# A change to a kernel

A Trainium2 kernel in raw Bass. Each change is traced through the code before it is run; then its result is given, and at the end why.

## The inputs

From the reference program:

~~~python
D_MODEL = 2048
BATCH = 1
SEQ = 512
DEPTH = 1
HEAD_DIM = D_MODEL // 16
A_HEADS = 6
A_KV_HEADS = 2
A_GROUP = A_HEADS // A_KV_HEADS
A_WINDOW = 128
B_HEADS = 6
B_PATTERNS = ((128, 1), (512, 4), (2048, 16))
M_HEADS = 4
MEM_LEN = 256
BLOCK = 128
REL_BUCKETS = 32
REL_MAX_EXACT = 16
REL_MAX_DISTANCE = 2048
D_FF = 5632
CONV_WIDTH = 3
EPS = 1e-6
NEG = -1e30
A_Q = A_HEADS * HEAD_DIM
A_KV = A_KV_HEADS * HEAD_DIM
B_W = B_HEADS * HEAD_DIM
M_W = M_HEADS * HEAD_DIM
MIX_WIDTH = A_Q + B_W + M_W
IN_COLS = A_Q + 2 * A_KV + 3 * B_W + M_W
REL_HEADS = A_HEADS + B_HEADS
kernel_name = "hybrid_swa_sink_dilated_mem_convffn"
_drawn_inputs = setup_inputs
def setup_inputs(seed: int = 0) -> dict:
    key = jax.random.key(seed)
    ks = jax.random.split(key, 20)
    f32 = jnp.float32
    def nrm(k, shape, scale):
        return jax.random.normal(k, shape, f32) * scale
    def gain(k, shape):
        return 1.0 + 0.05 * jax.random.normal(k, shape, f32)
    return {
        "x": nrm(ks[0], (BATCH, SEQ, D_MODEL), 1.0),
        "mem": nrm(ks[1], (BATCH, MEM_LEN, D_MODEL), 1.0),
        "rel_bias": nrm(ks[2], (REL_BUCKETS, REL_HEADS), 0.2),
        "g_mix_pre": gain(ks[3], (DEPTH, D_MODEL)),
        "w_in": nrm(ks[4], (DEPTH, D_MODEL, IN_COLS), D_MODEL ** -0.5),
        "a_sinks": nrm(ks[5], (DEPTH, A_HEADS), 0.5),
        "g_mem": gain(ks[6], (DEPTH, D_MODEL)),
        "w_mem_kv": nrm(ks[7], (DEPTH, D_MODEL, 2 * M_W), D_MODEL ** -0.5),
        "g_out": gain(ks[8], (DEPTH, MIX_WIDTH)),
        "w_out": nrm(ks[9], (DEPTH, MIX_WIDTH, D_MODEL), MIX_WIDTH ** -0.5),
        "g_mix_post": gain(ks[10], (DEPTH, D_MODEL)),
        "g_ffn_pre": gain(ks[11], (DEPTH, D_MODEL)),
        "w_up": nrm(ks[12], (DEPTH, D_MODEL, 2 * D_FF), D_MODEL ** -0.5),
        "conv_w": nrm(ks[13], (DEPTH, CONV_WIDTH, 2 * D_FF), CONV_WIDTH ** -0.5),
        "conv_b": nrm(ks[14], (DEPTH, 2 * D_FF), 0.01),
        "w_down": nrm(ks[15], (DEPTH, D_FF, D_MODEL), D_FF ** -0.5),
        "g_ffn_post": gain(ks[16], (DEPTH, D_MODEL)),
    }
def setup_inputs(seed=0):
    import zlib
    import numpy as np
    out = dict(_drawn_inputs(seed))
    spreads = {}
    factors = {'a_sinks': 8.0, 'conv_b': 6.922}
    for name, (base, spread) in spreads.items():
        noise = np.random.default_rng([zlib.crc32(name.encode()), seed]).standard_normal(out[name].shape)
        drawn = base * np.exp(spread * noise) if base else spread * noise
        out[name] = __import__('jax').numpy.asarray(drawn.astype(out[name].dtype))
    for name, factor in factors.items():
        out[name] = (out[name] * factor).astype(out[name].dtype)
    return out
~~~

## The kernel

This version passes the check below. Parts that the changes do not touch are left out, as marked.

~~~python
import math
from contextlib import ExitStack
import numpy as np
import concourse.bass as bass
from concourse import mybir
F32 = mybir.dt.float32
F32R = mybir.dt.float32r
BF16 = mybir.dt.bfloat16
ACT = mybir.ActivationFunctionType
ALU = mybir.AluOpType
AX = mybir.AxisListType
P = 128
D = 2048
S = 512
MEM = 256
HD = 128
TT = S // P
KT = D // P
MT = MEM // P
A_HEADS, A_KV, B_HEADS, M_HEADS = 6, 2, 6, 4
# ... lines 21 to 32 left out
FT = FF // P
# ... lines 34 to 39 left out
BLK = 512
UNIT = 2048
QTR = UNIT // 4
RLEN = 640
# ... lines 44 to 50 left out
U_OUT = U_M + 4
U_SPLIT = U_OUT + 8
U_FFN = U_SPLIT + 16
QK = KT // 2
HALF_S = S // 2
CHUNKS = FT // 2
N_PROD = 7
HPS = 2 * N_PROD
PAIRED = range(3, CHUNKS - 1)
# ... lines 60 to 67 left out
N_RING = N_DOWN - 4
P1, P2, P6, P5, P7, P3, P4 = range(N_PROD)
FROM_B11, FROM_B21, FROM_T2, FROM_T1, FROM_T3, FROM_B22, FROM_T4 = range(N_PROD)
OP_A11, OP_A12, OP_S2, OP_S1, OP_S3, OP_S4, OP_A22 = range(N_PROD)
LEFT_OF = {P1: OP_A11, P2: OP_A12, P6: OP_S2, P5: OP_S1, P7: OP_S3, P3: OP_S4, P4: OP_A22}
LEFT_COUNT = (2, 4, 6, 7, 8, 9, 10)
EARLY = [(c, p, f) for c, p in ((0, P1), (0, P2), (1, P2), (1, P1)) for f in range(2)]
SEQ = EARLY + [(c, p, f) for c in range(CHUNKS) for p in range(N_PROD) for f in range(2)
# ... lines 76 to 78 left out
SNAP_OF = (P1, P6, P5, P3)
# ... lines 80 to 115 left out
ITEMS = left_items()
# ... lines 117 to 125 left out
def load_window(i):
    last = stage_before(i)
    return max(ITEMS[i][0] - 7, H_DOWN - 7 if last is None else ITEMS[last][0] + 1)
# ... lines 129 to 185 left out
def norm_slots():
    out = {}
    for group, first, stride in (("A", 4 * (U_B + 8) + 1, 2), ("B", 4 * (U_M + 2) + 2, 1),
                                 ("M", SLOT_NORM_M, 0)):
        for i in range(TT + 1):
            out.setdefault(first + i * stride, []).append((group, i if i < TT else None))
    return out
NORM_AT = norm_slots()
NORM = {"A": (NB_A, SQ_X, 0, A_HEADS, N_A), "B": (NB_B, SQ_A, A_HEADS, B_HEADS, N_A + N_B),
# ... lines 195 to 200 left out
def out_unit(u):
    v = u - U_SPLIT
# ... lines 203 to 220 left out
def completions():
# ... lines 222 to 229 left out
    for first, chunks in ((U_V, 2), (U_KA, 0), (U_OUT, 2)):
        for c in range(chunks):
            for _ in range(3):
                before_last()
            out.append(("unit", first + 4 * c + 4))
        for u in range(U_KA, U_OUT, 2) if first == U_KA else ():
            before_last()
            out.append(("unit", u + 2))
    for i in range(4):
        before_last()
        out.append(("unit", U_SPLIT + 4 * i + 4))
# ... lines 241 to 257 left out
def bias_tables():
    dist = (S - 1) - np.arange(RLEN)
# ... lines 260 to 275 left out
def build(nc, x, mem, rel_bias, g_mix_pre, w_in, a_sinks, g_mem, w_mem_kv, g_out, w_out,
# ... lines 277 to 288 left out
    with ExitStack() as ctx:
        def sb(name, shape, dt=F32):
            return ctx.enter_context(nc.sbuf_tensor(name, shape, dt))
        def overlay(*parts):
            with ExitStack() as place:
                return [place.enter_context(nc.sbuf_tensor(n, s, d)) for n, s, d in parts]
# ... lines 295 to 300 left out
        (junk32,) = overlay(("junk32", [P, S], F32))
        junk = sb("junk", [P, D], BF16)
        neg_max = sb("neg_max", [P, N_TASKS])
        den = sb("den", [P, N_TASKS])
        rden = sb("rden", [P, N_TASKS])
        sinks = sb("sinks", [P, A_HEADS])
        ssq = sb("ssq", [P, 64])
        ssq_y = sb("ssq_y", [P, TT])
        mean0 = sb("mean0", [P, TT])
        mean_sq = sb("mean_sq", [P, N_BATCH, TT])
        root = sb("root", [P, N_BATCH, TT])
        rstd = sb("rstd", [P, N_BATCH, TT])
        raw = sb("raw", [P, 2, UNIT])
        w_hi = sb("w_hi", [P, 2, UNIT], F32R)
# ... lines 315 to 326 stand in the diff
        (mem_tok, hot, rel, stage, gain_stage, rsum) = overlay(
# ... lines 328 to 343 stand in the diff
        *quarters, snaps = overlay(*[(f"q{i}", [P, QK, 2 * P], F32) for i in range(4)],
                                   ("snaps", [P, 3, 2, HALF_S], F32))
        (_, g_row) = overlay(gap("skip_q", 24), ("g_row", [P, D], F32))
        (f0, _, d_snap) = overlay(("f0", [P, TT, 2, BLK], F32), gap("skip_raw", 16), ("d_snap", [P, 1536], F32R))
        strip_b = sb("strip_b", [P, B_HEADS, S])
        strip_a = sb("strip_a", [P, A_HEADS, 2 * P])
        k_a = sb("k_a", [P, A_KV, S])
        mk_t = sb("mk_t", [P, M_HEADS, MEM])
        mv = sb("mv", [P, MT, M_W])
        probs = sb("probs", [P, 2, S + 4])
        probs_t = sb("probs_t", [P, 2, S])
        x_tok = tokens[:, :].rearrange("p (t d) -> p t d", t=TT)
        v_tok = tokens[:, 0:TT * 1024].rearrange("p (t d) -> p t d", t=TT)
# ... lines 357 to 364 stand in the diff
        hp_raw = raw[:, :, :].rearrange("p s (h n) -> p (s h) n", h=2)
        ring = [ctx.enter_context(nc.psum_tensor(f"ring{i}", [P, BLK], F32)) for i in range(4)]
        side = [ctx.enter_context(nc.psum_tensor(f"side{i}", [P, BLK], F32)) for i in range(4)]
        score_ps, turn_ps, value_ps = side[0:2], side[2], side[3]
        reversed_bias = nc.dram_tensor("reversed_bias", [A_HEADS + B_HEADS, RLEN], F32)
        copies = nc.dram_tensor("copies", [A_HEADS + B_HEADS, P, RLEN], F32)
        x1_d = nc.dram_tensor("x1_d", [TT, P, D], F32)
        sa_d = nc.dram_tensor("sa_d", [N_PAIRS, P, SA_OPS, HALF_S], F32)
        t3_d = nc.dram_tensor("t3_d", [2, N_PAIRS, P, BLK], F32)
        sb_d = nc.dram_tensor("sb_d", [N_PAIRS, P, SB_OPS, HALF_S], F32)
        raw_in = [sem(f"raw_in{i}") for i in range(2)]
        mem_in, x_in = [sem(f"mem_in{i}") for i in range(3)], [sem(f"x_in{t}") for t in range(TT)]
        gain_mem_in = sem("gain_mem_in")
        gain_in, bias_in, conv_in, sinks_in = sem("gain_in"), sem("bias_in"), sem("conv_in"), sem("sinks_in")
# ... lines 379 to 383 left out
        x1_out = [sem(f"x1_out{t}") for t in range(TT)]
# ... lines 385 to 392 left out
        hi_done, lo_done, unit_used = sem("hi_done"), sem("lo_done"), sem("unit_used")
# ... lines 394 to 410 left out
        hp_hi_done, hp_lo_done, hp_used = sem("hp_hi_done"), sem("hp_lo_done"), sem("hp_used")
# ... lines 412 to 428 left out
        def wait_complete(eng, n):
            what, value = COMPLETE[n]
            eng.wait_ge(acc_ready if what == "acc" else unit_used, value)
# ... lines 432 to 463 left out
        def bank_width(c):
            return S if c in PAIRED else HALF_S
# ... lines 466 to 515 left out
        def half_at(e):
            if e >= N_RING:
                first = 2 * BLK * (e - N_RING)
                return [late[:, at:at + BLK] for at in (first, first + BLK)]
            return [w[:, e % 4, 0:half_width(e)] for w in (hp_hi, hp_lo)]
        region = {"hi": act_hi[:, :, :].rearrange("p k n -> p (k n)"),
                  "lo": act_lo[:, :, :].rearrange("p k n -> p (k n)"),
# ... lines 523 to 531 left out
        def left_op(kind, p, op, m):
            slot = p % SA_SLOTS if kind == "A" else p % SB_SLOTS
            cols = slice(op * HALF_S + m * P, op * HALF_S + (m + 1) * P)
            return [x[:, cols] for x in left_at(kind, slot)]
        def stage_at(i):
# ... lines 537 to 540 left out
            elif where < 8:
                at = (u_gate, u_val, c_gate, c_val)[where - 4][:, :, :].rearrange("p f n -> p (f n)")[:, 0:n]
# ... lines 543 to 561 left out
        def _(sp):
            def rows(w, first, count, cols):
                return w[first:first + count * P, cols].rearrange("(k p) n -> p k n", p=P)
            def strips(u):
# ... lines 566 to 576 left out
                if 0 <= h < A_HEADS + B_HEADS:
                    if h == 0:
                        sp.wait_ge(copied, 16 * (A_HEADS + B_HEADS))
                    dst, near = (strip_a[:, h, :], 2 * P) if h < A_HEADS else (strip_b[:, h - A_HEADS, :], S)
                    src = bass.AP(tensor=copies, offset=h * P * RLEN + S - near + P - 1,
# ... lines 582 to 638 left out
            def spill_x1(t):
                sp.wait_ge(x1_ready, 2 * t + 2)
                sp.dma_start(x1_d[t], resid[:, t, :]).then_inc(x1_out[t], 16)
            for u in range(U_OUT, U_FFN):
                c, kk, _ = out_unit(u)
# ... lines 644 to 648 left out
                if u == U_FFN - 2:
# ... lines 650 to 655 left out
            sp.wait_ge(x1_out[0], 16)
            sp.wait_ge(h_scaled, 1)
            load_early(0, "22", 0)
            sp.wait_ge(x1_out[1], 16)
            sp.wait_ge(h_scaled, 2)
            load_early(1, "21", 1)
            sp.wait_ge(lo_done, 4 * (U_FFN - 1))
            load_b("22", 0, b22_at)
            sp.wait_ge(lo_done, 4 * U_FFN)
# ... lines 665 to 669 left out
            def spill(c):
                for f in range(2):
                    sp.wait_ge(prod_done, 2 * c + f + 1)
                    if f == 0:
                        sp.dma_start(sa_d[c][:, 0, :], c_val[:, 0, 0:HALF_S]).then_inc(a_out[0], 16)
                    else:
                        sp.dma_start(sb_d[c][:, 1:3, :], c_val[:, 1, :].rearrange("p (o n) -> p o n", o=2)
                                     ).then_inc(a_out[1], 16)
            def spill_sums(c):
                sp.wait_ge(left_sum, 4 * c + 4)
                gate = [c_gate[:, f, :].rearrange("p (o n) -> p o n", o=2) for f in range(2)]
                sp.dma_start(sa_d[c][:, 1:3, :], gate[1]).then_inc(s_out[0], 16)
                sp.dma_start(sa_d[c][:, 3, :], c_gate[:, 0, HALF_S:S]).then_inc(s_out[1], 16)
                sp.dma_start(sb_d[c][:, 0, :], c_gate[:, 0, 0:HALF_S]).then_inc(s_out[2], 16)
# ... lines 684 to 704 left out
            def load_item(i):
                _, kind, p, _, _, where = ITEMS[i]
                last = stage_before(i)
                if last is not None:
                    sp.wait_ge(a_lo_done, last + 1)
                elif where < 4:
                    sp.wait_ge(*t_ready(CHUNKS - 1, "T4"))
                    sp.wait_ge(hp_lo_done, place(CHUNKS - 1, P5, 1) + 1)
# ... lines 713 to 729 left out
            for c in range(CHUNKS):
                more = c + 1 < CHUNKS
                if more:
                    sp.wait_ge(hp_lo_done, place(c, P5, 1) + 1)
                    load_b("21", c + 1, b21_at(c + 1))
                    sp.wait_ge(hp_lo_done, place(c, P7, 1) + 1)
                    load_b("12", c + 1, b12_at)
                else:
                    sp.wait_ge(*t_ready(c - 1, "T4"))
                    load_down(0)
                    sp.wait_ge(hp_lo_done, place(c, P7, 1) + 1)
# ... lines 741 to 746 left out
                if more:
                    sp.wait_ge(hp_lo_done, place(c, P3, 1) + 1)
                    load_b("22", c + 1, b22_at)
                    if c == 0:
                        sp.wait_ge(hp_lo_done, place(c, P4, 1) + 1)
# ... lines 752 to 754 left out
                else:
# ... lines 756 to 758 left out
                    sp.wait_ge(hp_lo_done, place(c, P3, 1) + 1)
                    load_down(2)
                    sp.wait_ge(hp_lo_done, place(c, P4, 1) + 1)
# ... lines 762 to 765 left out
            for w in range(first_load, H_DOWN + N_DOWN - 8):
# ... lines 767 to 770 left out
                if e % 2 == 0 and 4 <= e // 2 < N_STEP:
                    sp.wait_ge(hp_lo_done, H_DOWN + e - 6)
# ... lines 773 to 780 left out
                for w_back, rows_back in ((b1 + 2 * 6 + 1, (0, 1)), (b1 + 2 * 11 + 1, (2, 3))):
                    if w == w_back:
                        sp.wait_ge(hp_used, w + 1)
                        for t in rows_back:
                            sp.wait_ge(x1_out[t], 16)
# ... lines 786 to 804 left out
        def _(pool):
# ... lines 806 to 809 left out
            for c in range(PAIRED[0], CHUNKS):
                pool.wait_ge(hp_lo_done, place(c, P1, 1) + 1)
# ... lines 812 to 818 left out
                pool.wait_ge(hp_lo_done, place(c, P6, 1) + 1)
# ... lines 820 to 823 left out
        def _(act):
# ... lines 825 to 832 left out
            def split_hi(u, r):
                s = u % 2
                if r == 0:
                    act.wait_ge(raw_in[s], raw_count(u))
                    if u >= 2:
                        act.wait_ge(unit_used, u - 1)
# ... lines 839 to 862 left out
            def exponentials(n):
                kind, h, b = TASKS[n]
                _, nk = key_blocks(kind, b)
# ... lines 866 to 874 left out
            def copy_probs(n):
                kind, h, b = TASKS[n]
                _, nk = key_blocks(kind, b)
# ... lines 878 to 887 left out
            def group_norm(group, t):
                batch, n, head0, heads, stored = NORM[group]
                if t == 0:
                    act.wait_ge(o_stored, stored)
                if t is None:
                    take_root(batch)
                else:
                    square(resid[:, t, head0 * HD:(head0 + heads) * HD], heads * HD, n + t)
# ... lines 896 to 898 left out
            def x1_square(t, half):
                act.wait_ge(x1_ready, 2 * t + half + 1)
                square(resid[:, t, half * D // 2:(half + 1) * D // 2], D // 2, yx_square("x", t, half))
            def scale_h(t, cols):
                b = yx_batch("x", t)
                act.wait_ge(rstd_ready, b + 1)
                act.activation(x_tok[:, t, cols], resid[:, t, cols], ACT.Copy,
                               scale=rstd[:, b, 0:1]).then_inc(h_scaled_act, 1)
            def h_from_psum(half, pair):
                m = 8 * half + TURN_H[half].index(pair)
                act.wait_ge(h_turned, m + 1)
                for k in (2 * pair, 2 * pair + 1):
                    act.activation(x_tok[:, 2 * half:2 * half + 2, k * P:(k + 1) * P],
                                   side[m % 4][:, k % 2 * HALF_S:(k % 2 + 1) * HALF_S]
                                   .rearrange("p (t n) -> p t n", t=2),
                                   ACT.Copy, scale=gains[:, 3, k:k + 1]).then_inc(h_ready, 1)
            def left_to_hi(dst, src):
                act.activation(dst, src, ACT.Copy).then_inc(left_hi, 1)
            def h_to_hi(op, batch):
                k0 = QK * (op == OP_A12) + 4 * batch
                if op == OP_A11:
# ... lines 920 to 926 stand in the diff
                if (v, r) in ((4, 0), (4, 1)):
                    y_square(2, r)
                if (v, r) in ((8, 0), (8, 2)):
                    y_square(3, r // 2)
                    take_root(yx_batch("y", r // 2), 1)
                if v == 9 and r in (1, 2):
                    x1_square(0, r - 1)
                if (v, r) == (10, 0):
                    take_root(yx_batch("x", 0), 1)
                if v == 10 and r in (1, 2):
                    x1_square(1, r - 1)
                if (v, r) == (11, 0):
                    take_root(yx_batch("x", 1), 1)
                if v == 12 and r < 2:
                    y_square(2, 2 + r)
                if (v, r) == (12, 3):
                    for pair in range(4):
# ... lines 944 to 949 stand in the diff
                    h_to_hi(OP_A12, 1)
            act.wait_ge(gains_turned, 1)
            act.activation(gains[:, 0, :], side[3][:, 0:KT], ACT.Copy).then_inc(gains_ready, 1)
            act.wait_ge(gains_ready, 1)
            for k in range(4):
                turn_to_hi(TURN_MEM + k, m_hi[:, k, :], gains[:, 0, k:k + 1])
            for r in range(4):
                split_hi(0, r)
            for u in range(U_FFN - 1):
                for r in range(4):
                    split_hi(u + 1, r)
                    if u < U_MEM + 3 and r < 2:
                        for k in range(4 * (u + 1) + 2 * r, 4 * (u + 1) + 2 * r + 2):
                            turn_to_hi(TURN_MEM + k, m_hi[:, k, :], gains[:, 0, k:k + 1])
                    if (u, r) in SQUARE_AT:
# ... lines 965 to 987 left out
                    if 0 <= k < KT:
                        turn_to_hi(TURN_X + k, act_hi[:, k, :], gains[:, 1, k:k + 1])
# ... lines 990 to 994 left out
                    if k is not None:
                        turn_to_hi(TURN_O + k, act_hi[:, k, :], gains[:, 2, k:k + 1])
                    if U_OUT <= u < U_SPLIT and (u - U_OUT) % 4 == 3:
                        y_square((u - U_OUT) // 4, r)
                    if u >= U_SPLIT:
                        split_step(u - U_SPLIT, r)
                if u == U_OUT - 1:
                    copy_acc(N_ACC1 - 1)
                    for k in (3,):
                        turn_to_hi(TURN_O + k, act_hi[:, k, :], gains[:, 2, k:k + 1])
                if u == U_OUT + 2:
                    for k in range(12, KT):
                        turn_to_hi(TURN_O + k, act_hi[:, k, :], gains[:, 2, k:k + 1])
                    act.dma_start(g_row[:, :], g_mix_post.to_broadcast([P, D])).then_inc(g_in, 16)
                    act.dma_start(resid[:, :, :], x_d).then_inc(x_again, 16)
            def hp_to_hi(h):
                c, p, _ = SEQ[h]
                if h < 4:
                    act.wait_ge(unit_used, U_FFN - 1 + h // 2)
# ... lines 1014 to 1025 left out
                act.activation(hp_hi[:, h % 4, :].rearrange("p (k n) -> p k n", n=P), hp_source(h),
# ... lines 1027 to 1035 left out
            def item_to_hi(i):
                _, kind, _, slot, free, _ = ITEMS[i]
# ... lines 1038 to 1043 left out
            def keep(n, what, m):
                act.wait_ge(a_lo_done, (N_A0_ITEMS, N_F1_ITEMS)[n])
                bank = {"12": bank_x, "21": bank_y, "11": bank_v}[what]
                act.activation(f_at(n, m, what), bank[m][:, :], ACT.Copy).then_inc(f_kept, 1)
# ... lines 1048 to 1072 left out
            def begin_conv(c, val, f):
# ... lines 1074 to 1095 left out
                act.activation((c_gate, c_val)[val][:, f, :], (u_gate, u_val)[val][:, f, :], ACT.Identity,
                               bias=conv[:, 3, col:col + 1], scale=conv[:, 2, col:col + 1]).then_inc(conv_begun, 1)
            def gelu(c, f):
                act.wait_ge(tapped, 4 * c + f + 1)
                act.activation(c_gate[:, f, :], c_gate[:, f, :], ACT.Gelu_apprx_tanh).then_inc(gelu_done, 1)
            def snap_paired(c, i, f):
                first = c == PAIRED[0]
                if i == 0:
                    if first:
# ... lines 1105 to 1108 left out
                elif i == 1:
                    if not first:
# ... lines 1111 to 1121 left out
                else:
                    act.wait_ge(tapped, 4 * (c - 1) + 3 + f)
                    act.activation(u_val[:, f, 0:HALF_S], x_bank(c, f)[:, HALF_S:S], ACT.Copy).then_inc(snap_done, 1)
            def snap(c, i, f):
# ... lines 1126 to 1133 left out
                else:
                    if c > 0:
                        act.wait_ge(tapped, 4 * (c - 1) + 3 + f)
                    else:
                        act.wait_ge(left_lo, LEFT_COUNT[-1])
                    dst = u_val[:, f, 0:HALF_S]
                act.activation(dst, x_bank(c, f), ACT.Copy).then_inc(snap_done, 1)
            def sum_to_hi(op, batch=None):
                if op == OP_S2:
                    act.wait_ge(sum_ready, 2 * batch + 2)
                    src = s2_val
                elif op == OP_S1:
                    act.wait_ge(sum_ready, 3)
                    src = s1_val
# ... lines 1148 to 1153 stand in the diff
                    src = h_t(0, QK, QK)
                else:
                    act.wait_ge(left_lo, LEFT_COUNT[OP_S4])
                    src = h_t(1, QK, QK)
                k = slice(0, QK) if batch is None else slice(4 * batch, 4 * batch + 4)
                dst = lefts[op][0][:, k, :]
                if op in (OP_S2, OP_S1):
                    src = src[:, k, :]
                else:
                    dst = dst.rearrange("p k (t n) -> p k t n", t=2)
                left_to_hi(dst, src)
            def after(w):
                c, p, f = SEQ[w] if w < H_DOWN else (CHUNKS, w % HPS // 2, w % 2)
                s = 2 * p + f
# ... lines 1168 to 1189 left out
                if w == 9:
                    sum_to_hi(OP_S4)
                if w == 10:
                    sum_to_hi(OP_A22)
                if w == 11:
                    act.wait_ge(left_lo, LEFT_COUNT[-1])
                    for f in range(2):
                        act.wait_ge(c11_done, f + 1)
                        act.activation(u_gate[:, f, 0:HALF_S], snaps[:, 0, f, :], ACT.Copy).then_inc(c11_kept, 1)
# ... lines 1199 to 1253 left out
        def _(dve):
# ... lines 1255 to 1268 left out
            def make_t(c, name):
                t1, t2 = t1_at(c)[:, :, :], t2_at(c)[:, :, :]
                b12, b22 = b12_at[:, :, :], b22_at[:, :, :]
                if name == "T1":
                    if c > 0:
                        dve.wait_ge(hp_lo_done, place(c, P1, 1) + 1)
# ... lines 1275 to 1277 left out
                elif name == "T2":
                    dve.wait_ge(hp_lo_done, place(c - 1, P4, 1) + 1 if c else 2)
# ... lines 1280 to 1290 left out
                else:
                    dve.wait_ge(*b_landed("21", c))
                    dve.wait_ge(hp_lo_done, place(c, P6, 1) + 1)
# ... lines 1294 to 1299 left out
            def softmax_in(n):
# ... lines 1301 to 1305 left out
                if kind != "M":
# ... lines 1307 to 1312 left out
                    else:
                        strip = strip_b[:, h, S - w:S]
# ... lines 1315 to 1320 left out
            def store(n):
# ... lines 1322 to 1325 left out
                dve.tensor_scalar(resid[:, b, head * HD:(head + 1) * HD],
# ... lines 1327 to 1336 left out
            def scale_group(group):
                batch, n, head0, heads, _ = NORM[group]
                dve.wait_ge(squared, n + TT)
                rstd_batch(batch, ssq[:, ssq_col(n):ssq_col(n) + TT], TT, heads * HD)
                for t in range(TT):
                    o = resid[:, t, head0 * HD:(head0 + heads) * HD]
                    dve.tensor_scalar(o, o, rstd[:, batch, t:t + 1], None, ALU.mult).then_inc(o_scaled, 1)
# ... lines 1344 to 1360 left out
            def x1(t, half):
# ... lines 1362 to 1364 left out
                dve.scalar_tensor_tensor(out=resid[:, t, cols], in0=x_tok[:, t, cols],
                                         scalar=rstd[:, yx_batch("y", t), 0:1], in1=resid[:, t, cols],
# ... lines 1367 to 1377 left out
            def scale_h(t, cols=slice(0, D)):
                dve.wait_ge(x1_ready, 2 * t + 2)
                dve.tensor_scalar(x_tok[:, t, cols], resid[:, t, cols], rstd[:, yx_batch("x", t), 0:1], None,
                                  ALU.mult).then_inc(h_scaled, 1)
            def h_from_psum(pair):
                dve.wait_ge(h_turned, pair + 1)
                for k in (2 * pair, 2 * pair + 1):
                    dve.tensor_scalar(x_tok[:, 0:2, k * P:(k + 1) * P],
                                      side[pair % 4][:, k % 2 * HALF_S:(k % 2 + 1) * HALF_S]
                                      .rearrange("p (t n) -> p t n", t=2), gains[:, 3, k:k + 1], None,
                                      ALU.mult).then_inc(h_ready_dve, 1)
            def left_to_lo(n, dst, src, hi):
                dve.wait_ge(left_hi, n)
                dve.tensor_tensor(dst, src, hi.bitcast(F32), ALU.subtract).then_inc(left_lo, 1)
# ... lines 1392 to 1398 stand in the diff
                    y_gain(2, r - 1)
                if v == 8 and r in (0, 2):
                    t = r // 2
                    y_mean(t)
                    y_gain(3, t)
                    one_rstd(yx_batch("y", t))
                if v == 8 and r == 0:
                    dve.wait_ge(x_again, 16)
                if v == 9 and r < 2:
                    x1(0, r)
                if v == 10 and r < 2:
                    x1(1, r)
                    if r == 0:
                        x1_stats(0)
                    else:
                        one_rstd(yx_batch("x", 0))
                if (v, r) == (11, 0):
                    x1_stats(1)
                    one_rstd(yx_batch("x", 1))
                    scale_h(0)
                    scale_h(1)
                if v == 12 and r < 2:
                    y_gain(2, 2 + r)
                if (v, r) == (13, 3):
                    for pair in range(4, 8):
# ... lines 1424 to 1429 stand in the diff
                turn_to_lo(TURN_MEM + k, m_lo[:, k, :], m_hi[:, k, :], gains[:, 0, k:k + 1])
            for r in range(4):
                split_lo(0, r)
            for u in range(U_FFN - 1):
                for r in range(4):
                    split_lo(u + 1, r)
                    if u < U_MEM + 3 and r < 2:
                        for k in range(4 * (u + 1) + 2 * r, 4 * (u + 1) + 2 * r + 2):
                            turn_to_lo(TURN_MEM + k, m_lo[:, k, :], m_hi[:, k, :], gains[:, 0, k:k + 1])
                    if (u, r) == (U_MEM + 1, 2):
                        dve.wait_ge(bias_ready, 1)
                        for i in range(2):
                            dve.tensor_copy(rsum[:, i * RLEN // 2:(i + 1) * RLEN // 2],
                                            ring[2 + i][0:A_HEADS + B_HEADS, 0:RLEN // 2]).then_inc(bias_copied, 1)
# ... lines 1444 to 1472 left out
                    if 0 <= k < KT:
                        turn_to_lo(TURN_X + k, act_lo[:, k, :], act_hi[:, k, :], gains[:, 1, k:k + 1])
# ... lines 1475 to 1487 left out
                    if k is not None:
                        turn_to_lo(TURN_O + k, act_lo[:, k, :], act_hi[:, k, :], gains[:, 2, k:k + 1])
                    if U_OUT <= u < U_SPLIT and (u - U_OUT) % 4 == 3:
# ... lines 1491 to 1494 left out
                    if u >= U_SPLIT:
                        split_step(u - U_SPLIT, r)
                if u in (U_OUT - 1, U_OUT + 2):
                    for k in (3,) if u < U_OUT else range(12, KT):
                        turn_to_lo(TURN_O + k, act_lo[:, k, :], act_hi[:, k, :], gains[:, 2, k:k + 1])
            def hp_to_lo(h):
                dve.wait_ge(hp_hi_done, h + 1)
                if h < H_DOWN:
                    hi, lo = [w[:, h % 4, :].rearrange("p (k n) -> p k n", n=P) for w in (hp_hi, hp_lo)]
# ... lines 1504 to 1507 left out
                if h < H_DOWN and SEQ[h][1] == P1:
                    dve.scalar_tensor_tensor(out=lo, in0=src, scalar=-1.0, in1=hi.bitcast(F32), op0=ALU.mult,
                                             op1=ALU.subtract).then_inc(hp_lo_done, 1)
                else:
                    dve.tensor_tensor(lo, src, hi.bitcast(F32), ALU.subtract).then_inc(hp_lo_done, 1)
# ... lines 1513 to 1526 left out
                dve.tensor_tensor(halves[:, :, 1, :], halves[:, :, 0, :], both_times(b12), ALU.add).then_inc(block_sum, 1)
            def sums_b(d):
                dve.wait_ge(*blocks_in(d))
                plus(d, 1, 1, 3)
            def sum_t4(d):
                dve.wait_ge(block_sum, block_sum_count(d, "T2"))
                plus(d, 2, 0, 1)
            def by_token_tile(x):
                return x.rearrange("p k (t n) -> p k t n", t=2)
            a11, a12 = h_t(0, 0, QK), h_t(0, QK, QK)
            a21, a22 = h_t(1, 0, QK), h_t(1, QK, QK)
            def add(dst, a, b, op):
                dve.tensor_tensor(dst, a, b, op).then_inc(sum_ready, 1)
            def batch_of(x, batch):
# ... lines 1541 to 1547 stand in the diff
                dve.wait_ge(sum_ready, 2 * batch + 1)
                dve.wait_ge(x1_out[2], 16)
                add(batch_of(by_token_tile(s2_val[:, :, :]), batch), batch_of(a11, batch),
                    batch_of(by_token_tile(s1_val[:, :, :]), batch), ALU.subtract)
            def sum_s3():
                dve.wait_ge(sum_ready, 4)
                add(a11, a11, a21, ALU.subtract)
            def sum_s4():
                add(a12, a12, by_token_tile(s2_val[:, :, :]), ALU.subtract)
            def sum_to_lo(op, batch=None):
                src = {OP_S2: s2_val, OP_S1: s1_val, OP_S3: a11, OP_S4: a12, OP_A22: a22}[op]
                k = slice(0, QK) if batch is None else slice(4 * batch, 4 * batch + 4)
                hi, lo = [w[:, k, :] for w in lefts[op]]
                if op in (OP_S2, OP_S1):
                    src = src[:, k, :]
                else:
# ... lines 1564 to 1571 stand in the diff
            y_mean(2)
            y_gain(3, 2)
            one_rstd(yx_batch("y", 2))
            x1(2, 0)
            x1(2, 1)
            h_to_lo(OP_A12, 0)
            h_to_lo(OP_A12, 1)
            hp_to_lo(2)
            y_mean(3)
            y_gain(3, 3)
            one_rstd(yx_batch("y", 3))
            x1(3, 0)
            hp_to_lo(3)
            x1_stats(2)
# ... lines 1586 to 1592 left out
            def c11(c, f):
# ... lines 1594 to 1596 left out
                else:
                    dve.wait_ge(snap_done, snap_count(c, 0, f))
                    dve.wait_ge(tapped, 4 * (c - 1) + 1 + f)
                    dst = u_gate[:, f, 0:HALF_S]
                dve.tensor_tensor(dst, y_bank(c, f), snaps[:, 0, f, :], ALU.subtract).then_inc(c11_done, 1)
            def c22(c, f):
# ... lines 1603 to 1605 left out
                dve.tensor_tensor(u_val[:, f, HALF_S:S], snaps[:, 2, f, :], v_bank(c, f),
                                  ALU.subtract).then_inc(c22_done, 1)
            def c21(c, f):
                dve.tensor_tensor(u_gate[:, f, HALF_S:S], v_bank(c, f), snaps[:, 1, f, :],
                                  ALU.subtract).then_inc(c21_done, 1)
            def halves(x):
                return x[:, 0:HALF_S], x[:, HALF_S:S]
            def fold(dst, x, done):
                dve.tensor_tensor(dst, *halves(x), ALU.add).then_inc(done, 1)
            def c11_paired(c, f):
# ... lines 1616 to 1619 left out
                fold(u_gate[:, f, 0:HALF_S], kept_p[f], c11_folded)
            def c22_paired(c, f):
# ... lines 1622 to 1625 left out
                fold(u_val[:, f, HALF_S:S], kept_p[f], c22_folded)
            def c21_paired(c, f):
# ... lines 1628 to 1631 left out
                fold(u_gate[:, f, HALF_S:S], kept_u2[f], c21_folded)
            def c12(c, f):
                dve.wait_ge(snap_done, snap_count(c, 3, f))
                u = u_val[:, f, 0:HALF_S]
                dve.tensor_tensor(u, x_bank(c, f)[:, 0:HALF_S], u, ALU.add).then_inc(c12_done, 1)
            def taps(c, val, f):
                n = 4 * c + 2 * val + f + 1
                to, u, col = (c_gate, c_val)[val][:, f, :], (u_gate, u_val)[val][:, f, :], val * FT + 2 * c + f
                dve.wait_ge(conv_begun, 4 * c + (f + 1 if val else 3 + f))
                dve.scalar_tensor_tensor(out=to[:, 1:S], in0=u[:, 0:S - 1], scalar=conv[:, 1, col:col + 1],
                                         in1=to[:, 1:S], op0=ALU.mult, op1=ALU.add).then_inc(tap_added, 1)
                dve.wait_ge(tap_added, n)
                dve.scalar_tensor_tensor(out=to[:, 2:S], in0=u[:, 0:S - 2], scalar=conv[:, 0, col:col + 1],
                                         in1=to[:, 2:S], op0=ALU.mult, op1=ALU.add).then_inc(tapped, 1)
            def product(c, f):
                dve.wait_ge(gelu_done, 2 * c + f + 1)
                dve.wait_ge(tapped, 4 * c + 3 + f)
                dve.tensor_tensor(c_val[:, f, :], c_val[:, f, :], c_gate[:, f, :], ALU.mult).then_inc(prod_done, 1)
            def left_sums(c):
                def combine(dst, a, b, op):
                    dve.tensor_tensor(dst, a, b, op).then_inc(left_sum, 1)
                lo, hi = slice(0, HALF_S), slice(HALF_S, S)
                dve.wait_ge(prod_done, 2 * c + 2)
                combine(c_gate[:, 0, hi], c_val[:, 0, hi], c_val[:, 1, hi], ALU.subtract)
                combine(c_gate[:, 1, hi], c_val[:, 0, lo], c_val[:, 0, hi], ALU.subtract)
                dve.wait_ge(left_sum, 4 * c + 1)
                combine(c_gate[:, 0, lo], c_gate[:, 0, hi], c_val[:, 0, lo], ALU.subtract)
                dve.wait_ge(left_sum, 4 * c + 3)
                combine(c_gate[:, 1, lo], c_val[:, 1, lo], c_gate[:, 0, lo], ALU.add)
# ... lines 1661 to 1688 left out
            def after(w):
# ... lines 1690 to 1712 left out
                if w == 3:
# ... lines 1714 to 1716 left out
                    for batch in range(2):
                        sum_s1(batch)
                        sum_s2(batch)
                        hp_to_lo(6 + batch)
# ... lines 1721 to 1729 left out
                if w == 9:
                    sum_to_lo(OP_S4)
# ... lines 1732 to 1825 left out
        def _(pe):
            def three(dst, a_hi_, a_lo_, b_hi_, b_lo_, first, last):
                pe.matmul(dst, a_hi_, b_hi_, start=first, stop=False)
                pe.matmul(dst, a_hi_, b_lo_, start=False, stop=False)
                return pe.matmul(dst, a_lo_, b_hi_, start=False, stop=last)
            def tokens_quarter(u, r, k0, n, first, last, before=None, ks=range(4)):
                s = u % 2
                for k in ks:
                    if before is not None:
                        before(k0 + k)
                    mm = three(ring[n % 4][:, :], act_hi[:, k0 + k, r * P:(r + 1) * P],
                               act_lo[:, k0 + k, r * P:(r + 1) * P],
                               w_hi[:, s, k * BLK:(k + 1) * BLK], w_lo[:, s, k * BLK:(k + 1) * BLK],
                               first and k == 0, last and k == 3)
                return mm
            def pair_quarter(s, kh, r, bank, before=None):
                j = r // 2
                for k in range(4 * (r % 2), 4 * (r % 2) + 4):
# ... lines 1844 to 1846 left out
                    mm = three(bank[:, :], w_hi[:, s, c], w_lo[:, s, c], act_hi[:, 8 * kh + k, :],
                               act_lo[:, 8 * kh + k, :], kh == 0 and k == 0, kh == 1 and k == 7)
                return mm
            def turn(n, srcs):
# ... lines 1851 to 1854 left out
                for i, src in enumerate(srcs):
                    mm = pe.transpose(turn_bank(n)[:, i * P:(i + 1) * P], src, ident[:, :])
                mm.then_inc(turned, 1)
# ... lines 1858 to 1871 left out
            def turn_probs(n):
                kind, h, b = TASKS[n]
                _, nk = key_blocks(kind, b)
# ... lines 1875 to 1877 left out
                for i in range(nk):
                    mm = pe.transpose(turn_ps[:, i * P:(i + 1) * P], probs[:, n % 2, i * P:(i + 1) * P],
                                      ident[:, :])
                mm.then_inc(probs_turned, 1)
            def values(n):
# ... lines 1883 to 1887 left out
                for i in range(nk):
# ... lines 1889 to 1894 left out
                    mm = pe.matmul(value_ps[:, 0:HD],
                                   probs_t[:, n % 2, i * P:(i + 1) * P], v,
                                   start=(i == 0), stop=(i == nk - 1))
                mm.then_inc(values_ready, 1)
# ... lines 1899 to 1917 left out
            def bias_by_distance():
                pe.wait_ge(bias_in, 16 * 3)
                for i in range(2):
                    mm = pe.matmul(ring[2 + i][0:A_HEADS + B_HEADS, 0:RLEN // 2], rel[:, :],
                                   hot[:, i * RLEN // 2:(i + 1) * RLEN // 2], start=True, stop=True)
                mm.then_inc(bias_ready, 1)
            def conv_columns():
# ... lines 1925 to 1930 left out
                for i in range(1, 4):
                    mm = pe.transpose(ring[2][:, 8 * FT + (i - 1) * KT:8 * FT + i * KT],
                                      gain_stage[:, i, :], ident[0:KT, 0:KT])
                mm.then_inc(conv_turned, 1)
# ... lines 1935 to 1944 left out
            def turn_o(k):
                turn(TURN_O + k, [resid[:, t, k * P:(k + 1) * P] for t in range(TT)])
            def turn_h(half, pairs):
                for pair in pairs:
# ... lines 1949 to 1953 left out
                    for k in (2 * pair, 2 * pair + 1):
                        for t in range(2):
                            mm = pe.transpose(side[m % 4][:, (2 * (k % 2) + t) * P:(2 * (k % 2) + t + 1) * P],
                                              x_tok[:, 2 * half + t, k * P:(k + 1) * P], ident[:, :])
                    mm.then_inc(h_turned, 1)
# ... lines 1959 to 1963 left out
            for u in range(U_FFN):
# ... lines 1965 to 1979 left out
                for r in range(4):
# ... lines 1981 to 2009 left out
                    if u < U_V:
                        c, kk, t = u // 4, u % 4, r // 2
                        n = ACC_MEM + 2 * c + t
                        for k in (2 * (r % 2), 2 * (r % 2) + 1):
                            K = 4 * kk + k
                            mm = three(ring[n % 4][:, :], m_hi[:, K, t * P:(t + 1) * P],
# ... lines 2016 to 2019 left out
                    elif u < U_KA:
# ... lines 2021 to 2026 left out
                        mm = tokens_quarter(u, r, 4 * kk, n, kk == 0, kk == 3)
                        done = kk == 3
                    elif u < U_OUT:
# ... lines 2030 to 2033 left out
                        mm = pair_quarter(u % 2, kh, r, ring[n % 4])
                        done = kh == 1 and r % 2 == 1
                    else:
                        c, kk, ts = out_unit(u)
                        if u < U_SPLIT:
# ... lines 2039 to 2042 left out
                            pe.wait_ge(acc_free, bank_freed(c, t))
                        if u == U_SPLIT + 12 and r == 0:
                            pe.wait_ge(h_scaled, 2)
                            turn_h(0, range(4))
                        if u == U_SPLIT + 13 and r == 2:
                            turn_h(0, range(4, 8))
                        mm = tokens_quarter(u, t, 4 * kk, y_ring(c, t), kk == 0, kk == 3,
                                            turned_o if c == 0 and r == 0 else None, ks)
                        done = kk == 3 and ks[-1] == 3
                    if r == 3:
                        mm.then_inc(unit_used, 1)
                    elif done:
                        mm.then_inc(acc_ready, 1)
                if u == U_OUT - 1:
# ... lines 2057 to 2065 stand in the diff
                return pe.matmul(dst, lo, b_hi, start=False, stop=last, skip_group_check=True)
            def product(c, p, f):
                h = place(c, p, f)
                op_hi, op_lo = lefts[LEFT_OF[p]]
                bank = x_bank(c, f) if p in SNAP_OF else y_bank(c, f) if p == P2 else v_bank(c, f)
                if p == P1:
                    if c == 0:
                        pe.wait_ge(acc_free, y_index(2, 2 + f) + 1)
                    elif c == 1:
                        pe.wait_ge(h_ready, QK + 2 * (4 + f) + 2)
                    elif c - 1 in PAIRED:
                        pe.wait_ge(c12_done, folds(c - 1, f))
                    else:
                        pe.wait_ge(snap_done, snap_count(0 if c == 2 else c - 1, 3, f))
# ... lines 2080 to 2085 left out
                    pe.wait_ge(snap_done, snap_count(c, SNAP_OF.index(p) - 1, f))
                elif p == P7:
                    if c == 0:
                        pe.wait_ge(h_ready, QK + 2 * QK)
                    else:
                        pe.wait_ge(c21_done, 2 * (c - 1) + f + 1)
                else:
                    pe.wait_ge(c22_done, 2 * c + f + 1)
                pe.wait_ge(hp_lo_done, h + 1)
                if c == 0 and f == 0 and p > P6:
                    pe.wait_ge(left_lo, LEFT_COUNT[LEFT_OF[p]])
                for k in range(QK):
                    if c == 0 and f == 0 and p <= P6 and k % 4 == 0:
                        pe.wait_ge(left_lo, LEFT_COUNT[LEFT_OF[p]] - 1 + k // 4)
# ... lines 2100 to 2106 stand in the diff
                mm.then_inc(hp_used, 1)
            for h, (c, p, f) in enumerate(SEQ):
                product(c, p, f)
                if h == 3:
                    pe.wait_ge(h_scaled_act, 1)
                    pe.wait_ge(h_scaled, 4)
                    turn_h(1, TURN_H[1])
            def operands(d, half):
                pe.wait_ge(hp_lo_done, H_DOWN + HALF_ORDER.index((d, half)) + 1)
                if half == 0:
                    v, p = pass_pair(d)
                    pe.wait_ge(a_lo_done, ITEM_OF["AB"[v // 2], p][v % 2 and len(ITEM_OF["AB"[v // 2], p]) - 1] + 1)
            def bank_free(v, name, m):
                if v == 0:
# ... lines 2121 to 2124 left out
                else:
                    kept = {(1, "p3"): (0, "12"), (1, "p7"): (0, "21"), (1, "p1"): (0, "11"),
                            (2, "p6"): (1, "12"), (2, "p2"): (1, "21"), (2, "p4"): (1, "11")}.get((v, name))
                    last = {(1, "p5"): (0, "22a"), (3, "p6"): (1, "22a"), (3, "p2"): (0, "11"),
# ... lines 2129 to 2131 left out
                    if last:
                        pe.wait_ge(f_summed, sum_count(*last, m))
# ... lines 2134 to 2147 left out
            for d in range(N_STEP - 4):
                for half, names in enumerate((("p3", "p7"), ("p1", "p5")) if d < 2 * N_PAIRS else (("p6", "p2"), ("p4",))):
                    operands(d, half)
                    for name in names:
                        for m in range(2):
                            mm = down_product(d, name, m)
                    mm.then_inc(hp_used, 1)
            for half, names in ((0, ("p6", "p2")), (1, ("p4",))):
                for m in range(2):
                    for d in range(N_STEP - 4, N_STEP):
                        if m == 0:
                            operands(d, half)
                        for name in names:
                            mm = down_product(d, name, m)
                    mm.then_inc(down_ready, 1)
# ... lines 2163 to 2176 left out
def kernel(**inputs):
# ... lines 2178 to 2188 left out
    args.append(nc.dram_tensor("out", (1, S, D), F32, kind="ExternalOutput").ap())
# ... lines 2190 to 2192 left out
~~~

## The check

Each version is built for the chip and then run in the instruction-level simulator with its race detector on. The run must end, and the outputs must be finite and agree with the reference within bounds. A version can fail by a data race, a semaphore race, a deadlock, NaN or inf, wrong values, a read of memory that it has not written, or a refusal by the build. The simulator fills memory that was never written with NaN and refuses most reads of bytes that still belong to an earlier tile. The race detector takes semaphore waits and drains, with what follows from them, as order. Queue order serves between TensorE's matmuls and transposes, except in the row-tile case below; on another engine it does not order a compute instruction's write after an earlier compute instruction's read, whatever the distance. It also counts as data races, when nothing orders them, two engines on one PSUM bank and 32-partition quadrant, reads included; two matmuls from different row tiles of one tiling mode into one bank and quadrant; and two Pool instructions in which different Q7 cores both read or both write the same 16 partitions, the cores being counted from each operand's start partition. A wait on an engine's compute instruction covers its earlier compute instructions. Most reads of SBUF or PSUM bytes last written under another tensor's name are refused, padding included.

## Change 1, to the kernel above

~~~diff
--- before.py
+++ after.py
@@ -315,12 +315,10 @@
         w_lo = sb("w_lo", [P, 2, UNIT], F32R)
         hp_hi = w_hi[:, :, :].rearrange("p s (h n) -> p (s h) n", h=2)
         hp_lo = w_lo[:, :, :].rearrange("p s (h n) -> p (s h) n", h=2)
-        def left(name):
-            return ((f"{name}", [P, 2, QK, HALF_S], F32R),)
         def gap(name, kb):
             return name, [P, kb * 256], F32
-        (a22_both, u_gate, u_val, c_gate, c_val) = overlay(
-            *left("a22"), ("u_gate", [P, 2, S], F32), ("u_val", [P, 2, S], F32),
+        (a22, u_gate, u_val, c_gate, c_val) = overlay(
+            ("a22", [P, QK, S], F32R), ("u_gate", [P, 2, S], F32), ("u_val", [P, 2, S], F32),
             ("c_gate", [P, 2, S], F32), ("c_val", [P, 2, S], F32))
         (d_tok, f1) = overlay(("d_tok", [P, 4096], F32R), ("f1", [P, TT, 2, BLK], F32))
         tokens = sb("tokens", [P, TT * D])
@@ -328,16 +326,12 @@
             ("mem_tok", [P, MT, D], F32), ("hot", [REL_BUCKETS + 2, RLEN], F32),
             ("rel", [REL_BUCKETS + 2, A_HEADS + B_HEADS], F32), ("stage", [P, 4, P], F32), ("gain_stage", [KT, 4, P], F32),
             ("rsum", [A_HEADS + B_HEADS, RLEN], F32))
-        (a11_both, s2_both) = overlay(*left("a11"), *left("s2"))
         (x1_back_at,) = overlay(("x1_back_at", [P, TT, D], F32))
         act_hi = sb("act_hi", [P, KT, S], F32R)
-        (a12_both, s1_both) = overlay(*left("a12"), *left("s1"))
-        (_, s1_val) = overlay(gap("skip_s1", 24), ("s1_val", [P, QK, HALF_S], F32))
         (g_f, late) = overlay(("g_f", [P, D], F32), ("late", [P, 6144], F32R))
         act_lo = sb("act_lo", [P, KT, S], F32R)
         (m_hi, m_lo) = overlay(("m_hi", [P, KT, MEM], F32R), ("m_lo", [P, KT, MEM], F32R))
-        (s3_both, s4_both) = overlay(*left("s3"), *left("s4"))
-        (_, s2_val) = overlay(gap("skip_s3", 16), ("s2_val", [P, QK, HALF_S], F32))
+        (s3, s4) = overlay(("s3", [P, QK, S], F32R), ("s4", [P, QK, S], F32R))
         early = overlay(*[(f"early{i}", [P, QK, 2 * P], F32) for i in range(2)])
         (d_res,) = overlay(("d_res", [P, 8192], F32R))
         resid = sb("resid", [P, TT, D])
@@ -357,8 +351,9 @@
         qk = tokens[:, TT * 1024:].rearrange("p (c s) -> p c s", s=S)
         scrap = probs[:, :, :].rearrange("p a b -> p (a b)").bitcast(BF16)[:, 0:D]
         mk_tok = probs_t
-        both = (a11_both, a12_both, s2_both, s1_both, s3_both, s4_both, a22_both)
-        lefts = tuple((x[:, 0, :, :], x[:, 1, :, :]) for x in both)
+        both = (act_hi[:, 0:QK, :], act_lo[:, 0:QK, :], act_hi[:, QK:, :], act_lo[:, QK:, :], s3, s4, a22)
+        lefts = tuple((x[:, :, 0:HALF_S], x[:, :, HALF_S:]) for x in both)
+        s2_val, s1_val = [resid[:, t, :].rearrange("p (k n) -> p k n", n=HALF_S) for t in (2, 3)]
         kept_p = [snaps[:, f, :, :].rearrange("p h n -> p (h n)") for f in range(2)]
         kept_u2 = (snaps[:, 2, :, :].rearrange("p h n -> p (h n)"), junk32[:, :])
         raw_q = [raw[:, i, :].rearrange("p (k n) -> p k n", n=2 * P) for i in range(2)]
@@ -920,7 +915,7 @@
                     act.wait_ge(h_ready, 4 * batch + 4)
                 else:
                     act.wait_ge(h_ready_dve, 4 * batch + 4)
-                act.wait_ge(unit_used, U_SPLIT + 13)
+                act.wait_ge(unit_used, U_SPLIT + 13 + batch)
                 left_to_hi(lefts[op][0][:, 4 * batch:4 * batch + 4, :].rearrange("p k (t n) -> p k t n", t=2),
                            h_t(0, k0, 4))
             def split_step(v, r):
@@ -944,6 +939,7 @@
                         h_from_psum(0, pair)
                 if (v, r) == (13, 3):
                     h_to_hi(OP_A11, 0)
+                if (v, r) == (14, 0):
                     h_to_hi(OP_A11, 1)
                 if (v, r) == (14, 3):
                     h_to_hi(OP_A12, 0)
@@ -1148,6 +1144,7 @@
                 elif op == OP_S3:
                     act.wait_ge(sum_ready, 5)
                     act.wait_ge(t_done, t_count(0, "T3"))
+                    act.wait_ge(hp_lo_done, 6)
                     src = h_t(0, 0, QK)
                 elif op == OP_S4:
                     act.wait_ge(sum_ready, 6)
@@ -1392,7 +1389,7 @@
             def h_to_lo(op, batch):
                 k0 = QK * (op == OP_A12) + 4 * batch
                 hi, lo = [w[:, 4 * batch:4 * batch + 4, :].rearrange("p k (t n) -> p k t n", t=2) for w in lefts[op]]
-                dve.wait_ge(unit_used, U_SPLIT + 14)
+                dve.wait_ge(unit_used, U_SPLIT + 13 + batch)
                 left_to_lo(LEFT_COUNT[op] - 1 + batch, lo, h_t(0, k0, 4), hi)
             def split_step(v, r):
                 if v == 4 and r in (1, 2):
@@ -1424,6 +1421,7 @@
                         h_from_psum(pair)
                 if (v, r) == (14, 0):
                     h_to_lo(OP_A11, 0)
+                if (v, r) == (14, 1):
                     h_to_lo(OP_A11, 1)
             dve.wait_ge(gains_ready, 1)
             for k in range(4):
@@ -1541,7 +1539,7 @@
                 return x[:, 4 * batch:4 * batch + 4]
             def sum_s1(batch):
                 dve.wait_ge(h_ready, QK + 8 * (batch + 1))
-                dve.wait_ge(unit_used, U_FFN)
+                dve.wait_ge(x1_out[3], 16)
                 add(batch_of(by_token_tile(s1_val[:, :, :]), batch), batch_of(a21, batch), batch_of(a22, batch),
                     ALU.subtract)
             def sum_s2(batch):
@@ -1564,8 +1562,6 @@
                     hi, lo = by_token_tile(hi), by_token_tile(lo)
                 if op == OP_S3:
                     dve.wait_ge(hp_lo_done, 6)
-                if op == OP_S4:
-                    dve.wait_ge(x1_out[3], 16)
                 left_to_lo(LEFT_COUNT[op] - (batch == 0), lo, src, hi)
             hp_to_lo(0)
             hp_to_lo(1)
@@ -2057,9 +2053,8 @@
                     pe.wait_ge(acc_copied, N_ACC1)
                     turn_o(3)
             def two(bank, hi_lo, b_hi, b_lo, first, last):
-                pe.matmul(bank.rearrange("p (h n) -> p h n", h=2), b_hi, hi_lo, start=first, stop=False,
-                          skip_group_check=True)
-                return pe.matmul(bank[:, 0:HALF_S], b_lo, hi_lo[:, 0, :], start=False, stop=last, skip_group_check=True)
+                pe.matmul(bank, b_hi, hi_lo, start=first, stop=False, skip_group_check=True)
+                return pe.matmul(bank[:, 0:HALF_S], b_lo, hi_lo[:, 0:HALF_S], start=False, stop=last, skip_group_check=True)
             def three_more(dst, hi, lo, b_hi, b_lo, first, last):
                 pe.matmul(dst, hi, b_hi, start=first, stop=False, skip_group_check=True)
                 pe.matmul(dst, hi, b_lo, start=False, stop=False, skip_group_check=True)
@@ -2100,7 +2095,7 @@
                     w = slice(k * P, (k + 1) * P)
                     first, last = k == 0 and p not in (P6, P5, P3, P4), k == QK - 1
                     if c in PAIRED:
-                        mm = two(bank, both[LEFT_OF[p]][:, :, k, :], hp_hi[:, h % 4, w], hp_lo[:, h % 4, w], first, last)
+                        mm = two(bank, both[LEFT_OF[p]][:, k, :], hp_hi[:, h % 4, w], hp_lo[:, h % 4, w], first, last)
                     else:
                         mm = three_more(bank, hp_hi[:, h % 4, w], hp_lo[:, h % 4, w], op_hi[:, k, :], op_lo[:, k, :],
                                         first, last)
~~~

### Trace

1. Hunks in order.
   - Overlays: `a22_both` becomes `a22 [P, QK, S]`. `a11_both`, `s2_both`, `a12_both` and `s1_both` go. `s3`, `s4` become `[P, QK, S]`, and the gap views of `s1_val`, `s2_val` go.
   - Views: `both` is built from `act_hi`, `act_lo`, `s3`, `s4`, `a22`. `lefts` takes columns 0:256 as hi and 256:512 as lo. `s2_val`, `s1_val` are `resid` rows 2 and 3.
   - ACT `h_to_hi` and DVE `h_to_lo` wait for `U_SPLIT + 13 + batch`. A11 batch 1 moves to (14,0) on ACT and (14,1) on DVE.
   - ACT S3 gains `hp_lo_done` 6.
   - `sum_s1` swaps `unit_used, U_FFN` for `x1_out[3]` 16. The S4 lo step loses its `x1_out[3]` wait.
   - PE `two` and its call use flat `[P, 512]` operands.

2. Bytes. Each operand is 8 × 512 × 4 = 16 KiB per partition, as `[P, 2, 8, 256]` was. An `overlay` releases its place, so the following `sb` covers it. Old a11 and s2 lay on `act_hi` 0-16 and 16-32 KiB, while a12 and s1 lay on `act_lo`. The new slices `0:QK` and `QK:` have the same extents. `s3` covers `resid` rows 0 and 1, and `s4` covers rows 2 and 3. Old `s2_val` (gap 16) was already row 2, so only `s1_val` moves, from `act_lo` 24-32 KiB to row 3. `a22` keeps 16 KiB under `u_gate`..`c_val`. Space does not grow.

3. Index order of `both`: OP_A11=0, OP_A12=1, OP_S2=2, OP_S1=3, OP_S3=4, OP_S4=5, OP_A22=6. The tuple has act_hi low, act_lo low, act_hi high, act_lo high, s3, s4, a22, which matches.

4. Does A11 overwrite weights that PE still needs? The last output pass is v = 12..15, with `tokens_quarter(u, t, 4 * kk, ...)` reading `act_hi[:, 4kk..4kk+3]`. Batch 0 writes k 0..3 after `unit_used >= U_SPLIT + 13`, so v=12 (kk=0) is finished. Batch 1 writes k 4..7 after U_SPLIT + 14, so v=13 is finished. The old waits of 13 for hi (bytes 0-8 KiB, k 0..3) and 14 for lo (k 4..7) agree with that mapping of kk. DVE writes columns 256:512 of the same k, under the same bounds and after `left_hi`. A12 does the same on `act_lo`. `h_to_hi` carries `13 + batch`, a bound that is enough for each block of four k.

5. Can the new waits jam? On ACT, `split_step(14, 0)` follows `split_hi(U_SPLIT + 15, 0)`, which already waits for `unit_used, u - 1` = U_SPLIT + 14. The wait in A11 batch 1 is thus met on arrival. DVE at (14,0) needs left_hi 1, given by ACT at (13,3). DVE at (14,1) needs left_hi 2, given by ACT at (14,0), which depends on no later DVE step. The left_hi order stays 1, 2 for A11 and 3, 4 for A12, with A12 at (14,3). No cycle appears.

6. S2 and S1 land in k 8..15 of `act_hi` and `act_lo`, which v=14 and v=15 read. The direct wait on U_FFN is gone; what replaces it? `x1_out[3]` comes from `spill_x1(3)`, which waits for `x1_ready` 8, thus for `x1(3, 1)`. That needs the statistics of tile 3 over all column chunks, hence the last accumulation, and `completions` names it ("unit", U_SPLIT + 16) = U_FFN. ACT writes S2 only after `sum_ready` 2, which follows that wait on DVE. The order survives through the chain, though the body of `y_gain` is left out.

7. Row 3 as `s1_val`: who read it before DVE writes it?
   - The spill DMA ended at `x1_out[3]` 16; full 16 means the data has moved.
   - ACT's squares and its `scale_h` come before the half 1 `h_from_psum` on ACT, and `sum_s1` waits for `h_ready, QK + 8 * (batch + 1)`.
   - DVE's own read in `scale_h` is not ordered by its queue. It increments `h_scaled`. PE waits for `h_scaled` 4 before `turn_h(1, ...)`, then `h_turned` leads to ACT and `h_ready` back to DVE, which orders it.
   Row 2 has the same chain plus `x1_out[2]`.

8. Could `x1_out[3]` now be awaited too early, before SP can send it? `sum_s1` runs in DVE's `after(3)`. SP's chunk loop begins with `hp_lo_done` place(0, P5, 1) + 1 = 12, so the spill must stand before it. Lines 665-669 are left out. `sum_s2` already waits on `x1_out[2]` at the same point, so tile 2's spill is ahead of the loop, and lines 665-669 are the natural place for both. This is a small unproved residue.

9. S3 now interleaves: ACT's hi touches rows 0 and 1, both `early0` and `early1`. Formerly hi touched only row 0 and lo waited for `hp_lo_done` 6. ACT now waits for `hp_lo_done` 6, so h=4,5, the early chunk 1 P2 conversions, have been read by both engines (lo waits for hi). `t_done` T3 still stands for the other. `sum_ready` 5 follows the DVE block that issues `hp_to_lo(6)`, so 6 is always reached without ACT's S3.

10. S4 hi now covers parts of rows 2 and 3, so it kills `s1_val` as well as `s2_val`. Readers of `s1_val` are `sum_s2` (sum_ready up to 4), ACT's S1 hi and DVE's S1 lo. ACT waits for `sum_ready` 6 before S4, and S3 before that waits for `t_done` of T3. S1 lo is left_lo 7, ahead of S3's 8, and PE needs it at h=10. The place of `sum_to_lo(OP_S1)` on DVE is left out; any place ahead of T3 or `sum_s4` orders both it and the ACT read that feeds its `left_hi`. Nothing printed contradicts that. S4 lo follows left_hi 9, and the `x1_out[3]` wait it lost was taken earlier on DVE in `sum_s1`.

11. Names. `s2_val` and `s1_val` are read as `resid`, last written as `resid`. S4's source is `h_t(0, QK, QK)`, never `s2_val`, once `s4` is written. `act_hi`/`act_lo` slices are written and read under their own names, whole 512 columns before PE reads. `a22` inside DVE is a local for `h_t` and does not touch `both`, which is built earlier.

12. PE `two`: moving operand `[P, 512]` F32R, output 512 fp32, exactly one bank. Columns 0:256 get b_hi·hi and 256:512 get b_hi·lo, then `hi_lo[:, 0:HALF_S]` with b_lo adds to 0:256. That is the old arithmetic. Unpaired chunks use `op_hi[:, k, :]`, `[P, 256]` with unit step. Late reuse by `region` frees whole 16 KiB operands, whose extents did not move.

13. Weighing: no fault is found. The riskiest access is `s1_val` in `resid` row 3, closed before the write by `dve.wait_ge(x1_out[3], 16)` with the `h_ready` wait, and after it by `sum_ready` 6 ahead of S4. The residues are unseen placements of `spill_x1(3)` and `sum_to_lo(OP_S1)`. The forecast is a pass.

Verdict before the run: it passes the check (chance of passing: 86 in 100).

### Result

The version passed the check. It also gave the right result on a Trainium2 chip.

## Why change 1 passed

A near version deadlocked:

~~~text
DeadlockException: Deadlock detected!
simulate(): machine quiescent with 29 timeline(s) still parked — deadlock:
  core 0 I-1355: parked on SemWait { wait: SyncWait { sync_type: semaphore, id: 209, ant_name: Some("hp_lo_done"), wait_mode: sem_ge_imm, wait_value: Some(44), wait_reg: None }, receive_overhead_ns: 8 }
  core 0 I-14127: parked on SemWait { wait: SyncWait { sync_type: semaphore, id: 192, ant_name: Some("left_lo"), wait_mode: sem_ge_imm, wait_value: Some(4), wait_reg: None }, receive_overhead_ns: 29 }
[cut]
~~~

From that version to this one:

~~~diff
--- before.py
+++ after.py
@@ -940,6 +940,7 @@
                 if (v, r) == (13, 3):
                     h_to_hi(OP_A11, 0)
+                if (v, r) == (14, 0):
+                    h_to_hi(OP_A11, 1)
                 if (v, r) == (14, 3):
-                    h_to_hi(OP_A11, 1)
                     h_to_hi(OP_A12, 0)
                     h_to_hi(OP_A12, 1)
@@ -1421,5 +1422,5 @@
                 if (v, r) == (14, 0):
                     h_to_lo(OP_A11, 0)
-                if (v, r) == (15, 0):
+                if (v, r) == (14, 1):
                     h_to_lo(OP_A11, 1)
             dve.wait_ge(gains_ready, 1)
~~~

The easiest break is the slot in which `h_to_lo(OP_A11, 1)` is issued. DVE calls `split_step(u - U_SPLIT, r)` inside `for u in range(U_FFN - 1)`. With `U_FFN = U_SPLIT + 16`, the last v is 14, so the near version's `if (v, r) == (15, 0):` is never true and that lo step is never issued. Here `if (v, r) == (14, 1):` is reached.

In the near version DVE adds to `left_lo` once for A11 batch 0 and twice for A12, three in all before the next operands. The wait `LEFT_COUNT[LEFT_OF[p]] - 1 + k // 4` for P2 at k = 4 asks for 4. That is the message's `left_lo` wait of 4. P1's wait for 2 could be met by A12's increment instead.

The parked wait for `hp_lo_done` 44 is likely Pool's first: `place(3, P1, 1)` is 8 + 10 + 10 + 14 + 1 = 43, plus 1. It follows from the stall.

The deciding rule is in the code: a semaphore increment guarded by a loop index outside the loop's range never happens. In this version `left_lo` gets 2 from A11 and 4 after A12. ACT's `h_to_hi(OP_A11, 1)` at (14, 0) supplies the `left_hi` 2 that DVE's step needs.

The trace in hindsight. The forecast was right. Step 5 came nearest: it follows `left_hi` through DVE at (14, 1) and finds no cycle. It does not test whether v = 14 lies within `range(U_FFN - 1)`, nor count `left_lo` against PE's waits for P1 and P2, which is where the near version fails. Steps 6, 7, 8 and 10 rest partly on left-out lines: the body of `y_gain`, the placing of ACT's row reads, the calls of `spill_x1(3)`, and the place of `sum_to_lo(OP_S1)`. The simulator pass settles the doubts of steps 8 and 10 for the simulator, and the chip run gave the right result.

To carry over. When a change moves an increment to another (step, quarter) guard in an unrolled loop, check that the guard lies inside the loop's range, then count the semaphore up to each wait that depends on it.
